# A change to a kernel

A Trainium2 kernel in Tile. Each change is traced through the code before it is run; then its result is given, and at the end why.

## The inputs

From the reference program:

~~~python
D_MODEL = 1024
BATCH = 1
SEQ = 512
DEPTH = 2
HEAD_DIM = 64
N_TOK_HEADS = 12
N_KV_HEADS = 3
GQA_GROUP = N_TOK_HEADS // N_KV_HEADS
N_MEM_HEADS = 4
N_MEM = 256
Q_W = N_TOK_HEADS * HEAD_DIM
KV_W = N_KV_HEADS * HEAD_DIM
QM_W = N_MEM_HEADS * HEAD_DIM
IN_W = Q_W + 2 * KV_W + QM_W
MIX_WIDTH = Q_W + QM_W
D_FF = -(-8 * D_MODEL // (3 * 256)) * 256
N_MIXERS = 3
BLOCK = 128
A_RADIUS = 128
C_GROUPS = ((128, 1), (512, 4), (2048, 16))
ROPE_THETA = 500000.0
ROPE_DIMS = HEAD_DIM // 4
AXIAL_THETA = 10000.0
GRID_W = 64
EPS = 1e-6
N_A = (DEPTH + 2) // N_MIXERS
N_B = (DEPTH + 1) // N_MIXERS
ATTN_SCALE = HEAD_DIM ** -0.5
kernel_name = 'hybrid_interleaved_window_axial_dilated_encoder'
_drawn_inputs = setup_inputs
def setup_inputs(seed: int = 0) -> dict:
    key = jax.random.key(seed)
    ks = jax.random.split(key, 14)
    nrm = jax.random.normal
    f32 = jnp.float32
    return {
        'x': nrm(ks[0], (BATCH, SEQ, D_MODEL), f32),
        'mem': nrm(ks[1], (BATCH, N_MEM, D_MODEL), f32),
        'mem_norm_g': 1.0 + 0.02 * nrm(ks[2], (D_MODEL,), f32),
        'w_in': nrm(ks[3], (DEPTH, D_MODEL, IN_W), f32) * D_MODEL ** -0.5,
        'w_mem_kv': nrm(ks[4], (DEPTH, D_MODEL, 2 * QM_W), f32) * D_MODEL ** -0.5,
        'w_o': nrm(ks[5], (DEPTH, MIX_WIDTH, D_MODEL), f32) * MIX_WIDTH ** -0.5,
        'g_mix_pre': 1.0 + 0.02 * nrm(ks[6], (DEPTH, D_MODEL), f32),
        'g_mix_post': 1.0 + 0.02 * nrm(ks[7], (DEPTH, D_MODEL), f32),
        'attn_sink': 0.5 * nrm(ks[8], (N_A, N_TOK_HEADS), f32),
        'qk_norm_g': 1.0 + 0.02 * nrm(ks[9], (N_B, 2, HEAD_DIM), f32),
        'w_gate_up': nrm(ks[10], (DEPTH, D_MODEL, 2 * D_FF), f32) * D_MODEL ** -0.5,
        'w_down': nrm(ks[11], (DEPTH, D_FF, D_MODEL), f32) * D_FF ** -0.5,
        'g_ffn_pre': 1.0 + 0.02 * nrm(ks[12], (DEPTH, D_MODEL), f32),
        'g_ffn_post': 1.0 + 0.02 * nrm(ks[13], (DEPTH, D_MODEL), f32),
    }
def setup_inputs(seed=0):
    import zlib
    import numpy as np
    out = dict(_drawn_inputs(seed))
    spreads = {}
    factors = {'mem_norm_g': 4.064,
     'attn_sink': 64.0,
     'qk_norm_g': 8.0,
     'g_ffn_pre': 2.764,
     'g_ffn_post': 3.769}
    for name, (base, spread) in spreads.items():
        noise = np.random.default_rng([zlib.crc32(name.encode()), seed]).standard_normal(out[name].shape)
        drawn = base * np.exp(spread * noise) if base else spread * noise
        out[name] = __import__('jax').numpy.asarray(drawn.astype(out[name].dtype))
    for name, factor in factors.items():
        out[name] = (out[name] * factor).astype(out[name].dtype)
    return out
~~~

## The kernel

This version passes the check below.

~~~python
from contextlib import ExitStack
import numpy as np
import concourse.bass as bass
from concourse import mybir
F32 = mybir.dt.float32
F32R = mybir.dt.float32r
AF = mybir.ActivationFunctionType
OP = mybir.AluOpType
AX = mybir.AxisListType
P = 128
S = 512
NT = S // P
D = 1024
KD = D // P
DEPTH = 2
NH = 12
NG = 3
NMH = 4
HD = 64
NMEM = 256
DFF = 2816
NF = DFF // P
EPS = 1e-6
NPART = 2
BIG = 1e37
PACE = [dict(lag=1.75, vlag=0.514, jstep=0.2, kstep=0.5, klag=0.9, qoff=0.0, qlag=0.9, late=2.1),
        dict(lag=1.75, vlag=0.52, jstep=0.2, kstep=0.322, klag=1.386, qoff=0.0, qlag=0.9, late=1.541)]
def _unit_layout(w, k0, nk, c0, nc_):
    v = w[k0 * P:(k0 + nk) * P, c0:c0 + nc_].reshape(nk, P, nc_)
    return v.transpose(1, 0, 2).reshape(P, nk * nc_)
def _pack(w_in, w_mem_kv, w_o, w_gate_up, w_down):
    wkv = np.empty((DEPTH, 4, P, 768), np.float32)
    wq = np.empty((DEPTH, 4, 2, P, 1024), np.float32)
    wm = np.empty((DEPTH, 4, P, 1024), np.float32)
    wo = np.empty((DEPTH, 2, KD // 2, P, 1024), np.float32)
    wgu = np.empty((DEPTH, NF, 2, P, 1024), np.float32)
    wd = np.empty((DEPTH, 2, NF // 2, P, 1024), np.float32)
    for l in range(DEPTH):
        for u in range(4):
            wkv[l, u] = _unit_layout(w_in[l], 2 * u, 2, 768, 384)
            wm[l, u] = _unit_layout(w_mem_kv[l], 2 * u, 2, 0, 512)
        for c in range(4):
            c0 = 256 * c if c < 3 else 1152
            for u in range(2):
                wq[l, c, u] = _unit_layout(w_in[l], 4 * u, 4, c0, 256)
        for h in range(2):
            for u in range(KD // 2):
                wo[l, h, u] = _unit_layout(w_o[l], 2 * u, 2, 512 * h, 512)
            for u in range(NF // 2):
                wd[l, h, u] = _unit_layout(w_down[l], 2 * u, 2, 512 * h, 512)
        for f in range(NF):
            for b in range(2):
                wgu[l, f, b] = _unit_layout(w_gate_up[l], 0, KD, b * DFF + f * P, P)
    return dict(wkv=wkv, wq=wq, wm=wm, wo=wo, wgu=wgu, wd=wd)
def _tables():
    ident = np.eye(P, dtype=np.float32)
    r = np.arange(P)[:, None]
    c = np.arange(P)[None, :]
    mask = np.zeros((P, 3 * P), np.float32)
    mask[:, :P] = np.where(c >= r, 0.0, BIG)
    mask[:, 2 * P:] = np.where(c <= r, 0.0, BIG)
    def tab(pos, n, theta):
        e = (np.arange(0, n, 2, dtype=np.float32) / np.float32(n)).astype(np.float64)
        inv = (np.float64(theta) ** -e).astype(np.float32)
        ang = (pos.astype(np.float32)[:, None] * inv[None, :]).astype(np.float64)
        return np.cos(ang).astype(np.float32), np.sin(ang).astype(np.float32)
    pos = np.arange(S)
    ca, sa = tab(pos, 16, 500000.0)
    cr, sr = tab(pos // 64, 32, 10000.0)
    cc, sc = tab(pos % 64, 32, 10000.0)
    ta = np.stack([np.concatenate([ca, ca], 1), np.concatenate([-sa, sa], 1)])
    tb = np.stack([np.concatenate([cr, cr, cc, cc], 1), np.concatenate([-sr, sr, -sc, sc], 1)])
    ta = ta.reshape(2, NT, P, 16).transpose(2, 0, 1, 3).reshape(P, -1)
    tb = tb.reshape(2, NT, P, 64).transpose(2, 0, 1, 3).reshape(P, -1)
    return dict(ident=ident, mask=mask, ropea=np.ascontiguousarray(ta), ropeb=np.ascontiguousarray(tb))
def _rows(ap, n):
    return bass.AP(tensor=ap.tensor, offset=ap.offset, ap=[[0, P], [1, n]])
class Trunk:
    def __init__(self, tc, a):
        self.tc, self.nc, self.a = tc, tc.nc, a
    def pool(self, stack, name, side="left", **kw):
        return stack.enter_context(self.tc.tile_pool(name=name, bufs=1, side=side, reuse_waits="tile", **kw))
    def psum(self, stack, name):
        return stack.enter_context(self.tc.tile_pool(name=name, bufs=1, space=bass.MemoryType.PSUM,
                                                      reuse_waits="tile"))
    def unit(self, src, dst=None, put=None, x=0, pool=None):
        nc, n = self.nc, src.shape[-1]
        def load():
            raw = self.wraw.tile([P, 1024], F32, tag="raw", name="raw", bufs=3)
            hi, lo = [(pool or self.whl).tile([P, 1024], F32R, tag=z, name=f"w{z}", bufs=4) for z in ("hi", "lo")]
            nc.sync.dma_start(raw[:, :n], src)
            return raw, hi, lo
        def part(t, c0, c1):
            raw, hi, lo = t
            self.split(hi[:, c0:c1], lo[:, c0:c1], raw[:, c0:c1])
        if put is None:
            t = load()
            part(t, 0, n)
            return t[1:]
        box = []
        def first():
            box.append(load())
            dst.append(box[0][1:])
            part(box[0], 0, n // NPART)
        put(x, first)
        for z in range(1, NPART):
            put(x + z / 4, lambda z=z: part(box[0], z * n // NPART, (z + 1) * n // NPART))
    def mm3(self, out, lh, ll, rh, rl, first, last):
        mm = self.nc.tensor.matmul
        mm(out, lh, rh, start=first, stop=False)
        mm(out, lh, rl, start=False, stop=False)
        mm(out, ll, rh, start=False, stop=last)
    def split(self, hi, lo, src):
        self.nc.scalar.activation(hi, src, AF.Copy)
        self.nc.vector.tensor_sub(lo, src, hi.bitcast(F32))
    def split_scaled(self, hi, lo, src, r):
        self.nc.scalar.activation(hi, src, AF.Copy, scale=r)
        self.nc.vector.scalar_tensor_tensor(lo, src, r, hi.bitcast(F32), op0=OP.mult, op1=OP.subtract)
    def rstd(self, r, ss, n):
        g = self.nc.gpsimd
        g.tensor_scalar(r, ss, 1.0 / n, EPS, op0=OP.mult, op1=OP.add)
        g.tensor_tensor(r, r, self.mhalf[:, :r.shape[1]], op=OP.pow)
    def squares(self, x, ss, scratch):
        self.nc.scalar.activation(scratch, x, AF.Square, accum_out=ss)
    def norm_pool(self, stack):
        self.npool = self.pool(stack, "norm", side="right")
    def gain(self, src, tag):
        g = self.npool.tile([P, D], F32, tag=tag, name="gain", bufs=1)
        self.nc.sync.dma_start(g, _rows(src, D))
        return g
    def pre_norm(self, xt, g, his, los, t, scratch, nq=4, rs=None):
        nc = self.nc
        h = self.hbuf.tile([P, D], F32, tag="h", name="h", bufs=1)
        ss = self.small.tile([P, 1], F32, tag="ss", name="ss", bufs=4)
        r = rs[:, t:t + 1] if rs is not None else self.small.tile([P, 1], F32, tag="r", name="r", bufs=4)
        self.squares(xt, ss, scratch)
        self.rstd(r, ss, D)
        if rs is not None:
            nc.vector.tensor_mul(h, xt, g)
        else:
            nc.vector.scalar_tensor_tensor(h, xt, r, g, op0=OP.mult, op1=OP.mult)
        def turn():
            for b in range(2):
                tp = self.tps.tile([P, 4, P], F32, tag="t", name="tp", bufs=2)
                for k in range(4):
                    nc.tensor.transpose(tp[:, k], h[:, (4 * b + k) * P:(4 * b + k + 1) * P], self.ident)
                k0 = 4 * b
                sl = (slice(None), slice(k0 % nq, k0 % nq + 4), slice(t * P, (t + 1) * P))
                self.split(his[k0 // nq][sl], los[k0 // nq][sl], tp)
        return turn
    def scale_rows(self, rs):
        self.rs = rs
        self.rq = self.small.tile([P, NT], F32, tag="rq", name="rq", bufs=2)
        self.nc.gpsimd.tensor_scalar(self.rq, rs, -(HD ** -0.5), 1.0, op0=OP.mult, op1=OP.mult)
    def new_rs(self):
        return self.small.tile([P, NT], F32, tag="rs", name="rs", bufs=3)
    def new_hT(self):
        self.hT = [[self.hp.tile([P, 4, S], F32R, tag=f"h{q}{z}", name="hT", bufs=1) for q in range(2)]
                   for z in range(2)]
        return self.hT
    def hslice(self, z, k, c0, c1):
        return self.hT[z][k // 4][:, k % 4, c0:c1]
    def mk_tiles(self, pool):
        return dict(a=pool.tile([P, NMH, NMEM], F32R, name="kma", tag="kma"),
                    b=pool.tile([P, NMH, NMEM], F32R, name="kmb", tag="kmb"),
                    v=pool.tile([P, 2, NMH, P], F32R, name="vm", tag="vm"))
    def mem_kv(self, l, mk, mT, rs, stage):
        w = []
        def prod(m, st):
            if not w:
                w.extend(self.unit(self.a["wm"][l, u]) for u in range(4))
            ps = self.aps.tile([P, 512], F32, tag="acc", name="ps", bufs=2)
            for k in range(KD):
                ms = (slice(None), k, slice(m * P, (m + 1) * P))
                c = slice((k % 2) * 512, (k % 2) * 512 + 512)
                self.mm3(ps, mT[0][ms], mT[1][ms], w[k // 2][0][:, c], w[k // 2][1][:, c], k == 0, k == KD - 1)
            kv = ps.rearrange("p (z h d) -> p z h d", z=2, d=HD)
            st["k2"] = stage.tile([P, 4, P], F32R, tag="q2", name="k2", bufs=2)
            r = rs[:, m:m + 1]
            self.split_scaled(st["k2"][:, :, :HD], st["k2"][:, :, HD:], kv[:, 0], r)
            self.split_scaled(mk["v"][:, m, :, :HD], mk["v"][:, m, :, HD:], kv[:, 1], r)
        out = []
        for m in range(2):
            st = {}
            out += [lambda m=m, st=st: prod(m, st),
                    lambda m=m, st=st: self.keys(st["k2"], mk["a"], mk["b"], m, 4)]
        return out
    def keys(self, k2, ka, kb, t, n):
        nc = self.nc
        tp = self.tps.tile([P, 4, P], F32, tag="t", name="tp", bufs=2)
        for h in range(n):
            nc.tensor.transpose(tp[:, h], k2[:, h].bitcast(F32), self.ident)
        c = slice(t * P, (t + 1) * P)
        nc.scalar.activation(ka[:, :, c], tp[:, :n], AF.Copy)
        nc.vector.tensor_copy(kb[:HD, :, c], tp[HD:, :n])
        nc.vector.tensor_copy(kb[HD:, :, c], tp[:HD, :n])
    def rope_a(self, x, t, n):
        v = self.nc.vector
        tmp = self.core.tile([P, 4, 16], F32, tag="rt", name="rt", bufs=2)
        cs, sn = self.ropet[:, 0, t], self.ropet[:, 1, t]
        v.tensor_mul(tmp[:, :n, 0:8], x[:, :n, 8:16], sn[:, None, 0:8].to_broadcast([P, n, 8]))
        v.tensor_mul(tmp[:, :n, 8:16], x[:, :n, 0:8], sn[:, None, 8:16].to_broadcast([P, n, 8]))
        v.tensor_mul(x[:, :n, 0:16], x[:, :n, 0:16], cs[:, None, :].to_broadcast([P, n, 16]))
        v.tensor_add(x[:, :n, 0:16], x[:, :n, 0:16], tmp[:, :n])
    def rope_b(self, x, t, n, z):
        nc = self.nc
        v = nc.vector
        tmp = self.core.tile([P, 4, HD], F32, tag="rt", name="rt", bufs=2)
        ss = self.small.tile([P, 4], F32, tag="ss4", name="ss4", bufs=2)
        nc.scalar.activation(tmp[:, :n], x[:, :n], AF.Square)
        v.tensor_reduce(ss[:, :n], tmp[:, :n], axis=AX.X, op=OP.add)
        r = self.small.tile([P, 4], F32, tag="r4", name="r4", bufs=2)
        self.rstd(r[:, :n], ss[:, :n], HD)
        v.tensor_mul(x[:, :n], x[:, :n], r[:, :n, None].to_broadcast([P, n, HD]))
        gc, gs = self.gt[:, z, 0, t], self.gt[:, z, 1, t]
        for b in range(2):
            for h in range(2):
                o = slice(32 * b + 16 * h, 32 * b + 16 * h + 16)
                i = slice(32 * b + 16 * (1 - h), 32 * b + 16 * (1 - h) + 16)
                v.tensor_mul(tmp[:, :n, o], x[:, :n, i], gs[:, None, o].to_broadcast([P, n, 16]))
        v.tensor_mul(x[:, :n], x[:, :n], gc[:, None, :].to_broadcast([P, n, HD]))
        v.tensor_add(x[:, :n], x[:, :n], tmp[:, :n])
    def rope(self, l, x, t, n, z):
        if l == 0:
            self.rope_a(x, t, n)
        else:
            self.rope_b(x, t, n, z)
    def kv_pieces(self, l):
        nc = self.nc
        self.ka = self.core.tile([P, NG, S], F32R, name="ka", tag="ka")
        self.kb = self.core.tile([P, NG, S], F32R, name="kb", tag="kb")
        self.vs = self.core.tile([P, NT, NG, P], F32R, name="vs", tag="vs")
        w = [self.unit(self.a["wkv"][l, u]) for u in range(4)]
        def prod(t, st, u):
            if u == 0:
                st["ps"] = self.aps.tile([P, 512], F32, tag="acc", name="ps", bufs=2)
            ps = st["ps"]
            for k in (2 * u, 2 * u + 1):
                c = slice((k % 2) * 384, (k % 2) * 384 + 384)
                self.mm3(ps[:, :384], self.hslice(0, k, t * P, t * P + P), self.hslice(1, k, t * P, t * P + P),
                         w[u][0][:, c], w[u][1][:, c], k == 0, k == KD - 1)
            if u == 3:
                kv = ps[:, :384].rearrange("p (z h d) -> p z h d", z=2, d=HD)
                r = self.rs[:, t:t + 1]
                self.split_scaled(self.vs[:, t, :, :HD], self.vs[:, t, :, HD:], kv[:, 1], r)
                kx = self.core.tile([P, 4, HD], F32, tag="qx", name="kx", bufs=3)
                nc.scalar.activation(kx[:, :NG], kv[:, 0], AF.Copy, scale=r)
                self.rope(l, kx, t, NG, 1)
                st["k2"] = self.core.tile([P, 4, P], F32R, tag="q2", name="k2", bufs=3)
                self.split(st["k2"][:, :NG, :HD], st["k2"][:, :NG, HD:], kx[:, :NG])
        out = []
        for t in range(NT):
            st = {}
            out.append(([lambda t=t, st=st, u=u: prod(t, st, u) for u in range(4)],
                        lambda t=t, st=st: self.keys(st["k2"], self.ka, self.kb, t, NG)))
        return out
    def q_pieces(self, l, c, qTs, put, x0):
        nc = self.nc
        w = []
        for z in range(2):
            self.unit(self.a["wq"][l, c, z], w, put, x0 - 1.5 + z / 2)
        def prod(t, st, u):
            if c not in qTs:
                qTs[c] = self.core.tile([P, 4, S], F32R, tag="qT", name="qT", bufs=2)
            if u == 0:
                st["ps"] = self.aps.tile([P, 512], F32, tag="acc", name="ps", bufs=2)
            ps = st["ps"]
            for k in (2 * u, 2 * u + 1):
                cs = slice((k % 4) * 256, (k % 4) * 256 + 256)
                self.mm3(ps[:, :256], self.hslice(0, k, t * P, t * P + P), self.hslice(1, k, t * P, t * P + P),
                         w[k // 4][0][:, cs], w[k // 4][1][:, cs], k == 0, k == KD - 1)
            if u == 3:
                qx = self.core.tile([P, 4, HD], F32, tag="qx", name="qx", bufs=3)
                q = ps[:, :256].rearrange("p (h d) -> p h d", d=HD)
                if l == 1 and c < 3:
                    nc.scalar.activation(qx, q, AF.Copy, scale=self.rs[:, t:t + 1])
                else:
                    nc.scalar.activation(qx, q, AF.Copy, scale=self.rq[:, t:t + 1])
                if c < 3:
                    self.rope(l, qx, t, 4, 0)
                st["q2"] = self.core.tile([P, 4, P], F32R, tag="q2", name="q2", bufs=3)
                self.split(st["q2"][:, :, :HD], st["q2"][:, :, HD:], qx)
        def stage(t, st):
            if c:
                tp = self.aps.tile([P, 4, P], F32, tag="acc", name="tp", bufs=2)
            else:
                tp = self.tps.tile([P, 4, P], F32, tag="t", name="tp", bufs=2)
            for h in range(4):
                nc.tensor.transpose(tp[:, h], st["q2"][:, h].bitcast(F32), self.ident)
            nc.scalar.activation(qTs[c][:, :, t * P:(t + 1) * P], tp, AF.Copy)
        out = []
        for t in range(NT):
            st = {}
            out.append(([lambda t=t, st=st, u=u: prod(t, st, u) for u in range(4)],
                        lambda t=t, st=st: stage(t, st)))
        return out
    def score(self, hd, i):
        nc = self.nc
        nk, sink = hd["nk"], hd["sink"]
        if i == 0:
            hd["rng"] = [(max(0, z - 1), min(NT, z + 2)) if sink is not None else (0, nk) for z in range(NT)]
            hd["nm"] = self.small.tile([P, 4], F32, tag="nm", name="nm", bufs=4)
            hd["den"] = self.small.tile([P, 4], F32, tag="den", name="den", bufs=4)
            hd["p"] = []
        nm, den = hd["nm"], hd["den"]
        k0, k1 = hd["rng"][i]
        n = (k1 - k0) * P
        s = self.aps.tile([P, 512], F32, tag="s", name="s", bufs=3)
        qi = hd["q"]()[:, i * P:(i + 1) * P]
        nc.tensor.matmul(s[:, :n], qi, hd["ka"][:, k0 * P:k1 * P], start=True, stop=False)
        nc.tensor.matmul(s[:, :n], qi, hd["kb"][:, k0 * P:k1 * P], start=False, stop=True)
        w = 3 * P if sink is not None else nk * P
        p = self.core.tile([P, w], F32, tag=f"p{nk}", name="p", bufs=self.pbufs[nk])
        src = s
        if sink is not None:
            off = (k0 - i + 1) * P
            nc.vector.tensor_tensor_reduce(p[:, :n], s[:, :n], self.mask[:, off:off + n], scale=1.0,
                                           scalar=self.nsink[:, sink:sink + 1], op0=OP.add, op1=OP.min,
                                           accum_out=nm[:, i:i + 1])
            src = p
        else:
            nc.vector.tensor_reduce(nm[:, i:i + 1], s[:, :n], axis=AX.X, op=OP.min)
        nc.scalar.activation(p[:, :n], src[:, :n], AF.Exp, bias=nm[:, i:i + 1], scale=-1.0,
                             accum_out=den[:, i:i + 1])
        hd["p"].append(p)
        if i < NT - 1:
            return
        rd = self.small.tile([P, 4], F32, tag="rd", name="rd", bufs=4)
        if sink is not None:
            es = self.small.tile([P, 4], F32, tag="es", name="es", bufs=3)
            nc.scalar.activation(es, nm, AF.Exp, bias=self.sink[:, sink:sink + 1], scale=1.0)
            nc.vector.tensor_add(den, den, es)
        nc.vector.reciprocal(rd, den)
        for z, (k0, k1) in enumerate(hd["rng"]):
            n = (k1 - k0) * P
            self.pooled = nc.gpsimd.tensor_scalar(hd["p"][z][:, :n], hd["p"][z][:, :n], rd[:, z:z + 1], 1.0,
                                                  op0=OP.mult, op1=OP.mult)
    def turn(self, hd, j):
        nc = self.nc
        qs = [i for i in range(NT) if hd["rng"][i][0] <= j < hd["rng"][i][1]]
        m = len(qs)
        tp = self.tps.tile([P, 4, P], F32, tag="t", name="tp", bufs=2)
        for z, i in enumerate(qs):
            jj = j - hd["rng"][i][0]
            nc.tensor.transpose(tp[:, z], hd["p"][i][:, jj * P:(jj + 1) * P], self.ident)
        th = self.core.tile([P, 4, P], F32R, tag="th", name="th", bufs=4)
        tl = self.core.tile([P, 4, P], F32R, tag="tl", name="tl", bufs=4)
        self.split(th[:, :m], tl[:, :m], tp[:, :m])
        hd[j] = (qs[0] * P, (qs[-1] + 1) * P, th[:, :m].rearrange("p a b -> p (a b)"),
                 tl[:, :m].rearrange("p a b -> p (a b)"))
    def value(self, hd, j):
        nc = self.nc
        if j == 0:
            hd["o"] = self.aps.tile([P, S], F32, tag="pv", name="o", bufs=1)
        o, hg = hd["o"], hd["hg"]
        c0, c1, th, tl = hd[j]
        last = j == hd["nk"] - 1
        nc.tensor.matmul(o[:, c0:c1], hd["v"][j], th, start=(j == 0), stop=False, skip_group_check=True)
        nc.tensor.matmul(o[:, c0:c1], hd["v"][j], tl, start=False, stop=last, skip_group_check=True)
        if not last:
            return
        odd = hg % 2
        here = slice(HD, P) if odd else slice(0, HD)
        there = slice(0, HD) if odd else slice(HD, P)
        tmp = self.core.tile([P, S], F32, tag="tmp", name="tmp", bufs=2)
        nc.scalar.activation(tmp[here], o[there], AF.Copy)
        nc.vector.tensor_add(self.tok[here, hg // 2], o[here], tmp[here])
    def consts(self, glob, tmp):
        nc, a = self.nc, self.a
        self.ropet = glob.tile([P, 2, NT, 16], F32, name="ropet")
        nc.gpsimd.dma_start(self.ropet.rearrange("p a t d -> p (a t d)"), a["ropea"])
        self.sink = glob.tile([P, NH], F32, name="sink")
        self.nsink = glob.tile([P, NH], F32, name="nsink")
        nc.gpsimd.dma_start(self.sink, _rows(a["attn_sink"], NH))
        nc.gpsimd.tensor_scalar(self.nsink, self.sink, -1.0, 1.0, op0=OP.mult, op1=OP.mult)
        rt = tmp.tile([P, 2, NT, HD], F32, name="ropeb")
        nc.gpsimd.dma_start(rt.rearrange("p a t d -> p (a t d)"), a["ropeb"])
        g = tmp.tile([P, 2, HD], F32, name="qkg")
        nc.gpsimd.dma_start(g.rearrange("p z d -> p (z d)"), _rows(a["qk_norm_g"], 2 * HD))
        nc.gpsimd.tensor_scalar(g[:, 0], g[:, 0], -(HD ** -0.5), 1.0, op0=OP.mult, op1=OP.mult)
        self.gt = glob.tile([P, 2, 2, NT, HD], F32, name="gt")
        for z in range(2):
            nc.gpsimd.tensor_mul(self.gt[:, z, 0], rt[:, 0], g[:, z, None, :].to_broadcast([P, NT, HD]))
            for b in range(2):
                for h in range(2):
                    o = slice(32 * b + 16 * h, 32 * b + 16 * h + 16)
                    i = slice(32 * b + 16 * (1 - h), 32 * b + 16 * (1 - h) + 16)
                    nc.gpsimd.tensor_mul(self.gt[:, z, 1, :, o], rt[:, 1, :, o],
                                         g[:, z, None, i].to_broadcast([P, NT, 16]))
    def mixer(self, l, mk, late):
        nc = self.nc
        pc = PACE[l]
        if l == 0:
            self.mask = self.core.tile([P, 3 * P], F32, name="mask", tag="mask")
            nc.gpsimd.dma_start(self.mask, self.a["mask"])
        self.pbufs = {4: 12 if l == 0 else 10, 2: 6}
        qT, items = {}, []
        def put(x, f):
            items.append((x, len(items), f))
        def lay(tiles, x0, dx, lag):
            for t, (prods, last) in enumerate(tiles):
                for u, f in enumerate(prods):
                    put(x0 + (t + u / len(prods)) * dx, f)
                put(x0 + (t + 1) * dx + lag, last)
        def heads():
            for hg in range(NH + NMH):
                c, h = divmod(hg, 4)
                hd = dict(hg=hg, q=lambda c=c, h=h: qT[c][:, h], sink=hg if l == 0 and c < 3 else None)
                if c < 3:
                    hd.update(nk=NT, ka=self.ka[:, c], kb=self.kb[:, c], v=[self.vs[:, j, c] for j in range(NT)])
                else:
                    hd.update(nk=2, ka=mk["a"][:, h], kb=mk["b"][:, h], v=[mk["v"][:, j, h] for j in range(2)])
                for i in range(NT):
                    put(hg + i / 4, lambda hd=hd, i=i: self.score(hd, i))
                for j in range(hd["nk"]):
                    x = hg + pc["lag"] + j * (pc["jstep"] if c < 3 else 2 * pc["jstep"])
                    put(x, lambda hd=hd, j=j: self.turn(hd, j))
                    put(x + pc["vlag"], lambda hd=hd, j=j: self.value(hd, j))
        if True:
            def reload():
                with self.tc.issue_after(self.pooled.ins):
                    for z in "abv":
                        nc.gpsimd.dma_start(mk[z], self.spill[z])
            for z, f in enumerate(late):
                put(-8 * pc["kstep"] - 1 + (pc["late"] + z) * pc["kstep"], f)
            lay(self.kv_pieces(l), -8 * pc["kstep"] - 1, pc["kstep"], pc["klag"])
            lay(self.q_pieces(l, 0, qT, put, -4 * pc["kstep"] - 1), -4 * pc["kstep"] - 1, pc["kstep"], pc["klag"])
            for c in range(1, 4):
                x0 = 4 * c - 5 + pc["qoff"]
                lay(self.q_pieces(l, c, qT, put, x0), x0, 1, pc["qlag"])
            if l:
                put(1, reload)
            heads()
            for _, _, f in sorted(items, key=lambda z: z[:2]):
                f()
    def post_norm(self, t, o, y, ss, g, gn, resid, dst, rs):
        nc = self.nc
        xt = self.npool.tile([P, D], F32, tag="x", name="xt", bufs=2)
        nc.sync.dma_start(xt, resid[t])
        r = self.small.tile([P, 1], F32, tag="ro", name="ro", bufs=4)
        nc.gpsimd.tensor_tensor(r, ss[:, 0:1], ss[:, 1:2], op=OP.add)
        self.rstd(r, r, D)
        for h in range(2):
            c = slice(512 * h, 512 * h + 512)
            nc.vector.scalar_tensor_tensor(y[:, c], o[h], r, g[:, c], op0=OP.mult, op1=OP.mult)
        nc.vector.tensor_add(y, y, xt)
        nc.sync.dma_start(dst[t], y)
        if gn is not None:
            return self.pre_norm(y, gn, self.hT[0], self.hT[1], t, xt, rs=rs)
    def new_y(self):
        return self.npool.tile([P, D], F32, tag="y", name="y", bufs=2)
    def prod(self, ps, get, nk, k, t, wu):
        c = slice((k % 2) * 512, (k % 2) * 512 + 512)
        self.mm3(ps, get(0, k, t), get(1, k, t), wu[0][:, c], wu[1][:, c], k == 0, k == nk - 1)
    def mix_out(self, get, w, wpool, gpost, gpre, resid, dst):
        g, gn = self.gain(gpost, "gpost"), self.gain(gpre, "gpre")
        wu = [[self.unit(w[h, u], pool=wpool if h else None) for u in range(4)] for h in range(2)]
        self.new_hT()
        late = []
        for t in range(NT):
            ps = [self.mps.tile([P, 512], F32, tag="mm", name="ps", bufs=6) for _ in range(2)]
            ss = self.small.tile([P, 2], F32, tag="ss2", name="ss2", bufs=4)
            y = self.new_y()
            for h in range(2):
                for k in range(KD):
                    self.prod(ps[h], get, KD, k, t, wu[h][k // 2])
                self.squares(ps[h], ss[:, h:h + 1], y[:, 512 * h:512 * h + 512])
            late.append(self.post_norm(t, ps, y, ss, g, gn, resid, dst, None))
            if t:
                late.pop(0)()
        return late
    def ffn_out(self, get, w, gpost, gpre, resid, dst, rs):
        nc = self.nc
        g = self.gain(gpost, "gpost")
        gn = self.gain(gpre, "gpre") if gpre is not None else None
        o0 = [self.npool.tile([P, 512], F32, tag=f"o{t}", name="o0", bufs=1) for t in range(NT)]
        ss = self.small.tile([P, NT, 2], F32, tag="sso", name="sso", bufs=2)
        nu = NF // 2
        for h in range(2):
            ps = [self.mps.tile([P, 512], F32, tag="mm", name="ps", bufs=6) for _ in range(NT)]
            tail = nu - 4 if h else nu
            for u in range(tail):
                wu = self.unit(w[h, u])
                for t in range(NT):
                    for k in (2 * u, 2 * u + 1):
                        self.prod(ps[t], get, NF, k, t, wu)
            if h == 0:
                for t in range(NT):
                    nc.vector.tensor_copy(o0[t], ps[t])
                    self.squares(ps[t], ss[:, t, 0:1], self.new_y()[:, :512])
        wu = [self.unit(w[1, u]) for u in range(tail, nu)]
        if gn is not None:
            self.new_hT()
        late = []
        for t in range(NT):
            for k in range(2 * tail, NF):
                self.prod(ps[t], get, NF, k, t, wu[k // 2 - tail])
            y = self.new_y()
            self.squares(ps[t], ss[:, t, 1:2], y[:, 512:])
            late.append(self.post_norm(t, [o0[t], ps[t]], y, ss[:, t], g, gn, resid, dst, rs))
            if gn is not None and t:
                late.pop(0)()
        if rs is not None:
            self.scale_rows(rs)
        return late
    def ffn(self, l, fpool, late):
        nc = self.nc
        F = [[fpool.tile([P, 2, S], F32R, tag=f"f{q}{z}", name="f", bufs=1) for q in range(NF // 2)]
             for z in range(2)]
        w = {}
        def gate_up(f, c0, c1, pg):
            for b in range(2):
                for k in range(KD):
                    s = slice(k * P, (k + 1) * P)
                    self.mm3(pg[b][:, c0:c1], w[f][b][0][:, s], w[f][b][1][:, s], self.hslice(0, k, c0, c1),
                             self.hslice(1, k, c0, c1), k == 0, k == KD - 1)
        def act(f, c0, c1, pg):
            sl = self.npool.tile([P, D], F32, tag="y", name="sl", bufs=2)
            nc.scalar.activation(sl[:, c0:c1], pg[0][:, c0:c1], AF.Silu)
            nc.vector.tensor_mul(sl[:, c0:c1], sl[:, c0:c1], pg[1][:, c0:c1])
            self.split(F[0][f // 2][:, f % 2, c0:c1], F[1][f // 2][:, f % 2, c0:c1], sl[:, c0:c1])
        def banks():
            return [self.mps.tile([P, 512], F32, tag="mm", name="pg", bufs=6) for _ in range(2)]
        def units(f):
            w[f] = [self.unit(self.a["wgu"][l, f, b]) for b in range(2)]
        pgs = []
        for f in range(2):
            units(f)
            pgs.append(banks())
            gate_up(f, 0, 256, pgs[f])
        for z in late:
            z()
        for f in range(2):
            gate_up(f, 256, 512, pgs[f])
            act(f, 0, 512, pgs[f])
        for f in range(2, NF):
            units(f)
            pg = banks()
            gate_up(f, 0, 512, pg)
            act(f, 0, 512, pg)
        return lambda z, k, t: F[z][k // 2][:, k % 2, t * P:(t + 1) * P]
    def start(self, mk, tokp):
        nc, a = self.nc, self.a
        with ExitStack() as st:
            tmp = self.pool(st, "memtmp")
            mT = [tmp.tile([P, KD, NMEM], F32R, name=f"mT{z}") for z in range(2)]
            mk1 = self.mk_tiles(tmp)
            gm = self.gain(a["mem_norm_g"], "gpost")
            g0 = self.gain(a["g_mix_pre"][0], "gpre")
            rm, rs = self.new_rs(), self.new_rs()
            for m in range(2):
                xt = self.npool.tile([P, D], F32, tag="x", name="xt", bufs=2)
                nc.sync.dma_start(xt, a["mem"][0, m * P:(m + 1) * P])
                self.pre_norm(xt, gm, [mT[0]], [mT[1]], m, tmp.tile([P, D], F32, tag="scr", name="scr", bufs=2), nq=KD, rs=rm)()
            self.new_hT()
            steps = self.mem_kv(0, mk, mT, rm, tmp) + self.mem_kv(1, mk1, mT, rm, tmp)
            xs = []
            for t in range(NT):
                steps[2 * t]()
                xt = self.npool.tile([P, D], F32, tag="y", name="xt", bufs=2)
                nc.sync.dma_start(xt, a["x"][0, t * P:(t + 1) * P])
                xs.append(self.pre_norm(xt, g0, self.hT[0], self.hT[1], t, tmp.tile([P, D], F32, tag="scr", name="scr", bufs=2), rs=rs))
                if t:
                    steps[2 * t - 1]()
                    xs.pop(0)()
            self.scale_rows(rs)
            steps[-1]()
            self.consts(self.glob, tmp)
            for z in "abv":
                nc.gpsimd.dma_start(self.spill[z], mk1[z])
        return xs
    def run(self):
        tc, nc, a = self.tc, self.nc, self.a
        with ExitStack() as top:
            top.enter_context(tc.manual_schedule(engines={mybir.EngineType.PE}))
            glob = self.glob = self.pool(top, "glob")
            self.small = self.pool(top, "small")
            self.wraw = self.pool(top, "wraw")
            self.whl = self.pool(top, "whl")
            self.hp = self.pool(top, "hT")
            self.hbuf = self.pool(top, "h")
            self.tps = self.psum(top, "tps")
            dram = top.enter_context(tc.tile_pool(name="dram", bufs=1, space=bass.MemoryType.DRAM))
            xs = [[dram.tile([P, D], F32, name=f"x{i}{t}", tag=f"x{i}{t}") for t in range(NT)] for i in range(3)]
            self.spill = dict(a=dram.tile([P, NMH, NMEM], F32R, name="ska", tag="ska"),
                              b=dram.tile([P, NMH, NMEM], F32R, name="skb", tag="skb"),
                              v=dram.tile([P, 2, NMH, P], F32R, name="svm", tag="svm"))
            x0 = [a["x"][0, t * P:(t + 1) * P] for t in range(NT)]
            out = [a["out"][0, t * P:(t + 1) * P] for t in range(NT)]
            self.ident = glob.tile([P, P], F32, name="ident")
            nc.sync.dma_start(self.ident, a["ident"])
            self.mhalf = glob.tile([P, 4], F32, name="mhalf")
            nc.gpsimd.memset(self.mhalf, -0.5)
            norm = ExitStack()
            self.norm_pool(norm)
            late = []
            for l in range(DEPTH):
                mix = ExitStack()
                tokp = self.pool(mix, f"tok{l}")
                core = ExitStack()
                self.aps = self.psum(core, f"aps{l}")
                mkp = self.pool(core, f"mk{l}")
                mk = self.mk_tiles(mkp)
                if l == 0:
                    late = self.start(mk, tokp)
                norm.close()
                self.core = self.pool(core, f"core{l}")
                self.tok = tokp.tile([P, KD, S], F32, name="tok")
                self.mixer(l, mk, late)
                core.close()
                norm = ExitStack()
                self.norm_pool(norm)
                post = ExitStack()
                self.mps = self.psum(post, f"mps{l}")
                thp = self.pool(mix, f"tokhl{l}")
                tok = [[thp.tile([P, S], F32R, name=f"tok{k}{z}") for k in range(KD)] for z in range(2)]
                for k in range(KD):
                    self.split(tok[0][k], tok[1][k], self.tok[:, k])
                wop = self.pool(mix, f"wo{l}")
                late = self.mix_out(lambda z, k, t: tok[z][k][:, t * P:(t + 1) * P], a["wo"][l], wop,
                                    a["g_mix_post"][l], a["g_ffn_pre"][l], x0 if l == 0 else xs[1], xs[2 * l])
                mix.close()
                ff = ExitStack()
                fpool = self.pool(ff, f"f{l}")
                get = self.ffn(l, fpool, late)
                last = l == DEPTH - 1
                late = self.ffn_out(get, a["wd"][l], a["g_ffn_post"][l], None if last else a["g_mix_pre"][l + 1],
                                    xs[2 * l], out if last else xs[1], None if last else self.new_rs())
                ff.close()
                post.close()
            norm.close()
def kernel(x, mem, mem_norm_g, w_in, w_mem_kv, w_o, g_mix_pre, g_mix_post, attn_sink,
           qk_norm_g, w_gate_up, w_down, g_ffn_pre, g_ffn_post):
    import concourse.bacc as _bacc
    import concourse.tile as _tile
    from concourse.bass_utils import run_bass_kernel_spmd as _run
    arr = lambda v: np.ascontiguousarray(np.asarray(v))
    ins = dict(x=x, mem=mem, mem_norm_g=mem_norm_g, g_mix_pre=g_mix_pre, g_mix_post=g_mix_post,
               attn_sink=attn_sink, qk_norm_g=qk_norm_g, g_ffn_pre=g_ffn_pre, g_ffn_post=g_ffn_post)
    ins = {k: arr(v) for k, v in ins.items()}
    ins.update(_pack(*[arr(v) for v in (w_in, w_mem_kv, w_o, w_gate_up, w_down)]))
    ins.update(_tables())
    nc = _bacc.Bacc("TRN2", target_bir_lowering=False, num_devices=1)
    arrays, aps = {}, {}
    for name, v in ins.items():
        arrays[f"in_{name}_dram"] = v
        aps[name] = nc.dram_tensor(f"in_{name}_dram", v.shape, mybir.dt.from_np(v.dtype), kind="ExternalInput").ap()
    aps["out"] = nc.dram_tensor("out_0_dram", (1, S, D), F32, kind="ExternalOutput").ap()
    with _tile.TileContext(nc, schedule_with_timeline_sim=True) as tc:
        Trunk(tc, aps).run()
    r = _run(nc, [arrays], core_ids=[0])
    return r.results[0]["out_0_dram"]
~~~

## The check

Each version is built for the chip and then run in the instruction-level simulator with its race detector on. The run must end, and the outputs must be finite and agree with the reference within bounds. A version can fail by a data race, a semaphore race, a deadlock, NaN or inf, wrong values, a read of memory that it has not written, or a refusal by the build. The simulator fills memory that was never written with NaN and refuses most reads of bytes that still belong to an earlier tile. Tile gives a tile its slot at its first write; tiles of one tag take their slots in the order in which the code first writes them, while other ready work may be reordered; a deadlock over slots is found when the kernel is built. The race detector takes semaphore waits and drains, with what follows from them, as order. Queue order serves between TensorE's matmuls and transposes, except in the row-tile case below; on another engine it does not order a compute instruction's write after an earlier compute instruction's read, whatever the distance. It also counts as data races, when nothing orders them, two engines on one PSUM bank and 32-partition quadrant, reads included; two matmuls from different row tiles of one tiling mode into one bank and quadrant; and two Pool instructions in which different Q7 cores both read or both write the same 16 partitions, the cores being counted from each operand's start partition. A wait on an engine's compute instruction covers its earlier compute instructions. Most reads of SBUF or PSUM bytes last written under another tensor's name are refused, padding included.

## Change 1, to the kernel above

~~~diff
--- before.py
+++ after.py
@@ -23,8 +23,8 @@
 EPS = 1e-6
 NPART = 2
 BIG = 1e37
-PACE = [dict(lag=1.75, vlag=0.514, jstep=0.2, kstep=0.5, klag=0.9, qoff=0.0, qlag=0.9, late=2.1),
-        dict(lag=1.75, vlag=0.52, jstep=0.2, kstep=0.322, klag=1.386, qoff=0.0, qlag=0.9, late=1.541)]
+PACE = [dict(lag=2.0, vlag=0.514, jstep=0.2, kstep=0.5, klag=0.9, qoff=0.0, qlag=.9, late=2.1),
+ dict(lag=2.0, vlag=0.52, jstep=0.2, kstep=0.322, klag=1.386, qoff=0.0, qlag=.9, late=1.541)]
 def _unit_layout(w, k0, nk, c0, nc_):
     v = w[k0 * P:(k0 + nk) * P, c0:c0 + nc_].reshape(nk, P, nc_)
     return v.transpose(1, 0, 2).reshape(P, nk * nc_)
~~~

### Trace

1. The diff has one hunk, the `PACE` table. `lag` goes from 1.75 to 2.0 for both layers; `qlag=.9` equals `0.9`, and every other number is kept. No shape, operand or semaphore line changes. `lag` is read only in `mixer`, at `x = hg + pc["lag"] + j * (...)`, so only the places of `turn` and `value` among the sorted items move. The tags concerned are `p4`, `p2`, `s`, `th`, `tl`, `t`, `pv` and `tmp`.

2. What fixes the order: items run in `sorted(items, key=lambda z: z[:2])`, and `run` enters `manual_schedule(engines={mybir.EngineType.PE})`, so TensorE keeps this code order. Other engines may take other ready work. The question is therefore whether a score matmul can wait for a slot that only a later TensorE instruction frees.

3. `th`/`tl`, four buffers. Turns of a four-block head now sit at hg+2.0, 2.2, 2.4, 2.6, and values (`vlag` 0.52) at 2.52, 2.72, 2.92, 3.12. The next head's first turn at hg+3.0 reuses the slot read at 2.52, and its second at 3.2 reuses the one read at 2.72. `turn` and `value` move together, so these distances hold.

4. `pv`, one buffer. The value j=0 of head hg+1 comes at hg+3.52, after the last value of hg at 3.12 and its copy and add. The order is sound.

5. `p4` in layer 0, 12 buffers, four tiles per head. Head hg+3 i=0 at hg+3.0 takes the slot of head hg i=0. With the sink ranges, tile 0 spans blocks 0 to 1 and is last read by turn j=1 at hg+2.2; tiles 2 and 3 are last read at 2.6. All come earlier than 3.0.

6. `p4` in layer 1, 10 buffers, all ranges (0, 4). The eleventh tile is head hg+2 i=2 at hg+2.5 and needs tile 0 of hg, last read by turn j=3 at hg+2.6 (formerly 2.35). The exp of this score must now wait for a later turn. Does TensorE block? The matmul at 2.5 writes only `s`, of which three slots exist; the next score is at 2.75, after 2.6. One `s` slot is held, the turn issues, and the wait clears. This is a stall only.

7. `p2`, for the memory heads 12 to 15: `self.pbufs = {4: ..., 2: 6}`, `nk=2`, `sink` None in both layers, all ranges (0, 2). Each tile of head 12 is read by both turns, and `x = hg + lag + j * 2 * jstep` puts them at 14.0 and 12 + 2.0 + 0.4 = 14.4. Tile number 6 (from 0) is head 13 i=2 at 13.5, needing head 12's tile 0, free only after 14.4.

8. Scores before 14.4 that lack a `p2` slot: number 6 at 13.5, number 7 at 13.75, number 8 (head 14 i=0) at 14.0, number 9 (head 14 i=1) at 14.25. Each starts with `s = self.aps.tile(..., tag="s", bufs=3)`. For these heads `src = s`, and the exp that reads `s` writes `p`, so an `s` slot stays held until its `p` has a slot.

9. Numbers 6, 7 and 8 fill all three `s` slots. Number 9's matmul at 14.25 needs the slot of number 6, whose exp waits for head 12's tile 0. That tile waits for the transposes of `turn(12, 1)` at 14.4, behind number 9 on TensorE. The cycle is: matmul 9, `s` of 6, exp of 6, `p2` tile 0, turn at 14.4, matmul 9.

10. Can anything else free it? With lag 1.75 the turn stood at 14.15, ahead of 14.25, with exactly three scores held; that is why the earlier order ran. Tiles of one tag are first written in code order, so exp 8 cannot overtake exp 6, and reordering on ScalarE frees nothing. TensorE order is fixed.

11. Weighing: steps 3 to 6 give at most a stall. Step 9 is a closed cycle in layer 0 already, on every schedule, since it depends only on counts and on TensorE order. A deadlock over slots, found during the build, is the forecast; no data is computed wrongly before it.

Verdict before the run: it deadlocks (chance of passing: 3 in 100).

### Result

The version deadlocked.

~~~text
DeadlockException: Deadlock detected!
Tile raw_2661 (needed by I-2664, InstDMACopy from kernel.py::91) is waiting for a slot of tag 'raw' (without tag= or offset=, a tile's tag is its name) of pool 'wraw' (bufs=3); all of that tag's slots are held by raw_2643, raw_2649, raw_2655.
Tile p_2366 (needed by I-2368, InstActivation from kernel.py::323) is waiting for a slot of tag 'p2' of pool 'core0' (bufs=6); all of that tag's slots are held by p_2259, p_2278, p_2292, p_2310, p_2333, p_2352.
Tile s_2417 (needed by I-2418, InstMatmult from kernel.py::310) is waiting for a slot of tag 's' (without tag= or offset=, a tile's tag is its name) of pool 'aps0' (bufs=3); all of that tag's slots are held by s_2363, s_2381, s_2406.
If the tiles on a line above must be live at the same time, raise bufs= for their tag or give some of them another tag.
  line 649, in kernel: with _tile.TileContext(nc, schedule_with_timeline_sim=True) as tc:
~~~

## Trying a fix

Step 9 found it: p_2366 is number 6, refused by the six 'p2' tiles; s_2363, s_2381 and s_2406 are the scores of 6, 7 and 8; s_2417 is number 9. The second turn must precede 14.25; halving its step needs no SBUF or PSUM. The raw_2661 line is likely backlog.

~~~diff
--- before.py
+++ after.py
@@ -414,5 +414,5 @@
                     put(hg + i / 4, lambda hd=hd, i=i: self.score(hd, i))
                 for j in range(hd["nk"]):
-                    x = hg + pc["lag"] + j * (pc["jstep"] if c < 3 else 2 * pc["jstep"])
+                    x = hg + pc["lag"] + j * pc["jstep"]
                     put(x, lambda hd=hd, j=j: self.turn(hd, j))
                     put(x + pc["vlag"], lambda hd=hd, j=j: self.value(hd, j))
~~~

With `lag` 2.0, turn(12, 1) moves from 14.4 to 14.2, ahead of score 9 at 14.25. Only scores 6, 7 and 8 then hold 's' slots. Head 13 repeats this: 10, 11 and 12 wait, and its turn at 15.2 precedes 15.25. The 'th' slots needed at 14.0 and 14.2 are read at 13.514 and 13.714 (layer 1: 13.52 and 13.72). No space is added; the margin is just one item, as before the change. Chance of passing: 91 in 100.

The patched version passed the check.

The run confirms that both layers build and pass with `lag` 2.0, though not on a chip. The patch cures the fault. It gives up the 0.4 spacing of the memory heads' turns in both layers: head 12's second turn lands at 14.2, against 14.15 before the change. "must precede 14.25" holds only while `p2` has six buffers: by the counts a seventh would also break the cycle, which no run tested.

## Why change 1 failed

The rule comes from the code: in a head without a sink an `s` tile frees only after its Exp, which needs a `p` slot, and `manual_schedule` keeps TensorE in code order. With every `s` slot held by a score whose Exp waits, the turn that frees `p2` has to come before the next score. Before the change the turn at 14.15 stood ahead of the score at 14.25, so three waiting scores just fitted three `s` slots.

On a chip. The build stops while the instructions are being ordered, so no program exists and nothing reaches a chip.

The trace in hindsight. Steps 7 to 9 decided it and hold, and step 10's earlier value, 1.75 + 0.4 after 12, is indeed 14.15. The `pool 'core0'` in the message settles the claim of step 11 that layer 0 already fails.

Step 6's stall in layer 1, 2.5 against 2.6, recounts correctly, and the patched version leaves those places as they are and passes, so it is no deadlock. The `raw` wait was not foreseen, and it is no separate cause: it went away with the cycle.

To carry over. When a change delays consumers in a fixed TensorE order, count the producers issued before the consumer that frees a full tag, and compare those left without a slot with the buffers of the tag they hold while waiting. Do this for each head kind, since here only `p2` with six buffers failed.
